# A change to a kernel

A Trainium2 kernel in Tile. Each change is traced through the code before it is run; then its result is given, and at the end why.

## The inputs

From the reference program:

~~~python
D_MODEL = 1024
BATCH = 1
SEQ = 512
DEPTH = 1
D_INNER = 2 * D_MODEL
SSD_HEAD_DIM = 64
SSD_HEADS = D_INNER // SSD_HEAD_DIM
SSD_GROUPS = 4
SSD_HEADS_PER_GROUP = SSD_HEADS // SSD_GROUPS
SSD_STATE = 128
CONV_WIDTH = 4
CHUNK = 128
XBC_WIDTH = D_INNER + 2 * SSD_GROUPS * SSD_STATE
DT_MIN = 0.001
DT_MAX = 0.1
POOL_WINDOWS = (2, 4, 8, 16)
POOL_GROUPS = len(POOL_WINDOWS)
POOL_WIDTH = D_MODEL
POOL_GROUP_WIDTH = POOL_WIDTH // POOL_GROUPS
N_BRANCHES = 2
D_FF = 4 * D_MODEL
N_MOD = 6
NORM_EPS = 1e-5
IN_SPLITS = (D_INNER,
             D_INNER + XBC_WIDTH,
             D_INNER + XBC_WIDTH + SSD_HEADS,
             D_INNER + XBC_WIDTH + SSD_HEADS + POOL_WIDTH)
IN_COLS = IN_SPLITS[-1] + N_BRANCHES * D_MODEL
ML_H = 4
ML_HD = D_MODEL // 8
ML_W = ML_H * ML_HD
ML_CONV = 4
ML_CHUNK = 64
ATT_H = 8
ATT_KV = 2
ATT_HD = 64
ATT_W = ATT_H * ATT_HD
WINDOW = 128
ATT_BLOCK = WINDOW
ROPE_THETA = 10000.0
MIX_W = ML_W + ATT_W
D_FF_2 = 2816
FFN_CONV = 3
def setup_inputs(seed=0):
    out = dict(first_inputs(seed))
    for name, value in second_inputs(seed + 1).items():
        if name != "x":
            out[name + "_2"] = value
    return out
def setup_inputs(seed=0):
    import zlib
    import numpy as np
    out = dict(_drawn_inputs(seed))
    spreads = {}
    factors = {'b_ada': 2.996,
     'conv_b': 8.0,
     'd_skip': 3.982,
     'ssd_norm_w': 3.702,
     'pre_mix_g_2': 4.133,
     'ml_conv_b_2': 64.0,
     'ml_i_b_2': 200.0,
     'ml_norm_g_2': 7.549,
     'attn_sinks_2': 4.611,
     'attn_norm_g_2': 4.135,
     'post_mix_g_2': 3.939,
     'pre_ffn_g_2': 2.952,
     'ffn_conv_b_2': 7.444,
     'post_ffn_g_2': 3.82}
    for name, (base, spread) in spreads.items():
        noise = np.random.default_rng([zlib.crc32(name.encode()), seed]).standard_normal(out[name].shape)
        drawn = base * np.exp(spread * noise) if base else spread * noise
        out[name] = __import__('jax').numpy.asarray(drawn.astype(out[name].dtype))
    for name, factor in factors.items():
        out[name] = (out[name] * factor).astype(out[name].dtype)
    return out
~~~

## The kernel

This version passes the check below. Parts that the changes do not touch are left out, as marked.

~~~python
from contextlib import ExitStack
import concourse.bass as bass
import concourse.tile as tile
from concourse import mybir
from concourse._compat import with_exitstack
F32 = mybir.dt.float32
F32R = mybir.dt.float32r
AF = mybir.ActivationFunctionType
ALU = mybir.AluOpType
AX = mybir.AxisListType
PSUM = bass.MemoryType.PSUM
P = 128
S = 512
D = 1024
NCH = 4
NEG = -1.0e30
C_ID, C_TRI, C_STR, C_LAST, C_NEG, C_ATT, C_CNT, C_COS, C_SIN = (
    0, 128, 256, 384, 512, 640, 896, 960, 1088)
C_W = 1216
@with_exitstack
def hybrid_kernel(
    ctx: ExitStack,
    tc: tile.TileContext,
    x, c, w_ada, b_ada, norm_mix_w, w_in, conv_w, conv_b, dt_bias, a_log, d_skip, ssd_norm_w,
    w_branch_ssd, pool_w, pool_scale, w_branch_pool, w_out, norm_mlp_w, w_up, w_down,
    norm_final_w, c_2, w_ada_2, b_ada_2, pre_mix_g_2, w_in_2, ml_conv_w_2, ml_conv_b_2,
    ml_i_b_2, ml_f_b_2, ml_norm_g_2, attn_sinks_2, attn_norm_g_2, w_out_2, post_mix_g_2,
    pre_ffn_g_2, w_up_2, ffn_conv_w_2, ffn_conv_b_2, w_down_2, post_ffn_g_2,
    consts,
    out,
):
    nc = tc.nc
    V, SC, G, PE = nc.vector, nc.scalar, nc.gpsimd, nc.tensor
    act = SC.activation
    dma = nc.sync.dma_start
    cp = ctx.enter_context(tc.tile_pool(name="cp", bufs=1))
    up = ctx.enter_context(tc.tile_pool(name="up", bufs=UB))
    wp = ctx.enter_context(tc.tile_pool(name="wp", bufs=WB))
    sp = ctx.enter_context(tc.tile_pool(name="sp", bufs=2))
    pp = ctx.enter_context(tc.tile_pool(name="pp", bufs=4, space=PSUM))
    def U(name, dt=F32):
        return up.tile([P, 512], dt, tag="u", name=name)
    def U129(name):
        return up.tile([P, 4, 129], F32, tag="u", name=name)
    def PS(name):
        return pp.tile([P, 512], F32, tag="ps", name=name)
    def PG(name):
        return pp.tile([P, 512], F32, tag="pg", name=name)
    def RAW(shape):
        return wp.tile(shape, F32, tag="raw", name="wraw", bufs=RB)
    def const(name, shape, dt=F32):
        return cp.tile(shape, dt, tag=name, name=name)
    def small(name, shape, dt=F32, bufs=2):
        return sp.tile(shape, dt, tag=name, name=name, bufs=bufs)
    def f(t):
        return t.bitcast(F32)
    def rows(a):
        if len(a.shape) == 1:
            return a.rearrange("(j p) -> j p", p=P)
        if len(a.shape) == 2:
            return a.rearrange("o (j p) -> (o j) p", p=P)
        return a.rearrange("o k (j p) -> (o k j) p", p=P)
    def stage(parts):
        raw = small("colraw", [P, P])
        o = 0
        for a in parts:
            dma(out=raw[o:o + a.shape[0]], in_=a)
            o += a.shape[0]
        return raw, o
    def columns(name, staged):
        raw, n = staged
        ps = PS("colps")
        PE.transpose(ps[:, 0:n], raw[0:n], ident[0:n, 0:n])
        t = const(name, [P, n])
        act(out=t, in_=ps[:, 0:n], func=AF.Copy)
        return t
    K = const("consts", [P, C_W])
    dma(out=K[:, 0:C_LAST], in_=consts[:, 0:C_LAST])
    stA = stage([rows(a) for a in (c, c_2, norm_mix_w, b_ada)])
    xa = x.rearrange("o (t p) (q n) -> p (o t) q n", p=P, n=512)
    X = []
    for t in range(NCH):
        row = []
        for q in range(2):
            u = U("x")
            dma(out=u, in_=xa[:, t, q])
            row.append(u)
        X.append(row)
    ident = K[:, C_ID:C_ID + P]
    tri = K[:, C_TRI:C_TRI + P]
    strict = K[:, C_STR:C_STR + P]
    last = K[:, C_LAST:C_LAST + P]
    ones = const("ones", [P, P])
    G.memset(ones, 1.0)
    mhalf = const("mhalf", [P, 16])
    G.memset(mhalf, -0.5)
    colA = columns("colA", stA)
    nm_col, ba_col = colA[:, 16:24], colA[:, 24:72]
    tc16 = small("tc16", [P, 16])
    act(out=tc16, in_=colA[:, 0:16], func=AF.Tanh, scale=0.5)
    csil = const("csil", [P, 16])
    V.scalar_tensor_tensor(out=csil, in0=tc16, scalar=1.0, in1=colA[:, 0:16], op0=ALU.add, op1=ALU.mult)
    V.tensor_scalar(out=csil, in0=csil, scalar1=0.5, scalar2=None, op0=ALU.mult)
    mod = [const("mod1", [P, 48]), const("mod2", [P, 48])]
    ada_w, bcol = [w_ada, w_ada_2], [ba_col, None]
    def ada_part(ci, srcs):
        n = len(srcs)
        kn = 8 // n
        acc = U("adacc2")[:, 0:n * P] if n > 1 else small("adacc", [P, P], bufs=ADB)
        for k0 in range(0, 8, kn):
            raw = RAW([P, kn, n * P])
            for i, col in enumerate(srcs):
                dma(out=raw[:, :, i * P:(i + 1) * P],
                    in_=ada_w[ci][0, k0 * P:(k0 + kn) * P, col * P:(col + 1) * P].rearrange("(k p) n -> p k n", p=P))
            for k in range(kn):
                s_ = csil[:, 8 * ci + k0 + k:8 * ci + k0 + k + 1]
                if k0 + k == 0:
                    V.tensor_scalar(out=acc, in0=raw[:, k], scalar1=s_, scalar2=None, op0=ALU.mult)
                else:
                    V.scalar_tensor_tensor(out=acc, in0=raw[:, k], scalar=s_, in1=acc, op0=ALU.mult, op1=ALU.add)
        def close():
            ps = PS("adaps")
            for i, col in enumerate(srcs):
                PE.matmul(ps[:, i:i + 1], lhsT=acc[:, i * P:(i + 1) * P], rhs=ones[:, 0:1], start=True, stop=True)
                V.tensor_tensor(out=mod[ci][:, col:col + 1], in0=ps[:, i:i + 1], in1=bcol[ci][:, col:col + 1], op=ALU.add)
        return close
    ada_todo = [(0, 16 + i) for i in range(8)] + [(0, 32 + i) for i in range(8)] + [(0, 24 + i) for i in range(8)] \
        + [(0, 40 + i) for i in range(8)] + [(1, i) for i in range(48)]
    pump_rate = [0, 0]
    ada_open = []
    def pump():
        pump_rate[1] += 1
        if ada_todo and pump_rate[0] and pump_rate[1] % pump_rate[0] == 0:
            ada_next()
    def ada_close(n):
        while len(ada_open) > n:
            ada_open.pop(0)()
    def ada_next(hold=False):
        if not hold:
            ada_close(1)
        elif len(ada_open) >= ADB - 2 or not ada_todo:
            return
        ci, col = ada_todo.pop(0)
        ada_open.append(ada_part(ci, [col]))
    def ada_until(ci, sec):
        while ada_todo and any(t == (ci, sec * 8 + i) for t in ada_todo for i in range(8)):
            ada_next()
        ada_close(0)
    def cols_to_rows(name, col):
        res = []
        for q in range(2):
            dg = U("dg")
            for j in range(4):
                V.tensor_scalar(out=dg[:, j * P:(j + 1) * P], in0=ident, scalar1=col[:, q * 4 + j:q * 4 + j + 1],
                                scalar2=None, op0=ALU.mult)
            ps = PS("rowps")
            PE.matmul(ps, lhsT=ones, rhs=dg, start=True, stop=True)
            t = U(name)
            act(out=t, in_=ps, func=AF.Copy)
            res.append(t)
        return res
    def gain_col(name, scale, w_col, n=8):
        t = const(name, [P, n])
        V.scalar_tensor_tensor(out=t, in0=scale, scalar=1.0, in1=w_col, op0=ALU.add, op1=ALU.mult)
        return t
    def hilo(raw, shape):
        hi = wp.tile(shape, F32R, tag="hi", name="whi")
        lo = wp.tile(shape, F32R, tag="lo", name="wlo")
        act(out=hi, in_=raw, func=AF.Copy)
        V.tensor_tensor(out=lo, in0=raw, in1=f(hi), op=ALU.subtract)
        return hi, lo
    def split_w(parts, kt=8):
        with tc.high_priority(offset=AHEAD):
            res = load_w(parts, kt)
        for _ in range(0, kt, 4):
            pump()
        return res
    def load_w(parts, kt):
        res = []
        for k0 in range(0, kt, 4):
            kn = min(4, kt - k0)
            raw = RAW([P, kn, 256])
            o = 0
            for a in parts:
                m = a.shape[-1]
                dma(out=raw[:, :, o:o + m], in_=a[k0 * P:(k0 + kn) * P].rearrange("(k p) n -> p k n", p=P))
                o += m
            hi, lo = hilo(raw[:, :, 0:o], [P, kn, o])
            res += [(hi[:, k], lo[:, k]) for k in range(kn)]
        return res
    def gemm_a(w, m, acts, n0=0, n1=S, ps=None):
        ps = ps or PG("ga")
        n = len(acts)
        i = 0
        for (wh, wl), (h, l) in zip(w, acts):
            for a, b in ((wh, h), (wh, l), (wl, h)):
                PE.matmul(ps[:, n0:n1], lhsT=a[:, m * P:(m + 1) * P], rhs=b[:, n0:n1], start=i == 0, stop=i == 3 * n - 1)
                i += 1
        return ps
# ... lines 200 to 202 left out
        held = []
        def mm(k, hi, lo, ts):
            h, l = acts[k]
            for t in ts:
                for j, (a, b) in enumerate(((h, hi), (h, lo), (l, hi))):
                    PE.matmul(pss[t][:, 0:ncols], lhsT=a[:, t * P:(t + 1) * P], rhs=b,
                              start=k == 0 and j == 0, stop=k == n - 1 and j == 2)
# ... lines 210 to 221 left out
    def gemm_full(wmat, acts, evac, tail=4, groups=((0, 1), (2, 3))):
        pss = [[PG("gb"), PS("gb")] for _ in range(NCH)]
        n = len(acts)
        tail = min(tail, n)
        held = []
        def mm(i, w, ts):
            for t in ts:
                h, l = (a[:, t * P:(t + 1) * P] for a in acts[i][1])
                for j, (a, b) in enumerate(((h, 0), (h, 1), (l, 0))):
                    for q in range(2):
                        PE.matmul(pss[t][q], lhsT=a, rhs=w[b][:, q * 512:(q + 1) * 512],
                                  start=i == 0 and j == 0, stop=i == n - 1 and j == 2)
        for i in range(n):
            k = acts[i][0]
            raw = RAW([P, 1024])
            dma(out=raw, in_=wmat[k * P:(k + 1) * P, :])
            w = hilo(raw, [P, 1024])
            if i % 2 and i < n - tail:
                ada_next(True)
            if i < n - tail:
                mm(i, w, range(NCH))
            else:
                mm(i, w, groups[0])
                held.append((i, w))
        evac(groups[0], pss)
        for ts in groups[1:]:
            for i, w in held:
                mm(i, w, ts)
            evac(ts, pss)
    def pair(name):
        return U(name + "h", F32R), U(name + "l", F32R)
    def split(src, p, scale=1.0):
        act(out=p[0], in_=src, func=AF.Copy)
        V.tensor_tensor(out=p[1], in0=src, in1=f(p[0]), op=ALU.subtract)
    def rsqrt(ss, n, eps, name):
        v = small(name + "v", [P, ss.shape[-1]])
        V.tensor_scalar(out=v, in0=ss, scalar1=1.0 / n, scalar2=eps, op0=ALU.mult, op1=ALU.add)
        r = small(name + "r", [P, ss.shape[-1]])
        G.tensor_tensor(out=r, in0=v, in1=mhalf[:, 0:ss.shape[-1]], op=ALU.pow)
        return r
    def row_ss(X, t):
        ss = small("nss", [P, 2], bufs=4)
        for q in range(2):
            j = U("njunk")
            act(out=j, in_=X[t][q], func=AF.Square, accum_out=ss[:, q:q + 1])
        s1 = small("ns1", [P, 1], bufs=4)
        V.tensor_tensor(out=s1, in0=ss[:, 0:1], in1=ss[:, 1:2], op=ALU.add)
        return s1
    def x_hat(X, t, r):
        row = []
        for q in range(2):
            u = U("nx")
            V.tensor_scalar(out=u, in0=X[t][q], scalar1=r, scalar2=None, op0=ALU.mult)
            row.append(u)
        return row
    def h_tile(xh, j, p, ts, gc, bc, on_act=False, bank=PS):
# ... lines 278 to 283 left out
        if on_act:
            act(out=tmp[:, 0:w], in_=ps[:, 0:w], func=AF.Identity, scale=gc, bias=bc)
            act(out=p[0][:, o], in_=tmp[:, 0:w], func=AF.Copy)
        else:
            act(out=p[0][:, o], in_=ps[:, 0:w], func=AF.Identity, scale=gc, bias=bc)
            V.tensor_scalar(out=tmp[:, 0:w], in0=ps[:, 0:w], scalar1=gc, scalar2=bc, op0=ALU.mult, op1=ALU.add)
        V.tensor_tensor(out=p[1][:, o], in0=tmp[:, 0:w], in1=f(p[0])[:, o], op=ALU.subtract)
    def norm_pair(X, H, ts, eps, gcol, bcol, bank=PS):
        xh = {}
        for t in ts:
            xh[t] = x_hat(X, t, rsqrt(row_ss(X, t), D, eps, "n"))
        for j in range(8):
            h_tile(xh, j, H[j], ts, gcol[:, j:j + 1], bcol[:, j:j + 1], bank=bank)
    def first_tiles(ws, acts):
        pss = [PG("ga") for _ in range(4)]
        for n0 in (0, 256):
            for i in range(4):
                gemm_a(ws[i // 2], i % 2, acts, n0, n0 + 256, pss[i])
        return pss
    def conv(ps, name, cols, taps, b):
        o = U(name)
        act(out=o, in_=ps, func=AF.Identity, scale=cols[taps - 1], bias=b)
        for d in range(1, taps):
            V.scalar_tensor_tensor(out=o[:, d:], in0=ps[:, 0:S - d], scalar=cols[taps - 1 - d],
                                   in1=o[:, d:], op0=ALU.mult, op1=ALU.add)
        return o
    def silu2(u):
        t = U("silt")
        act(out=t, in_=u, func=AF.Tanh)
        V.scalar_tensor_tensor(out=u, in0=t, scalar=1.0, in1=u, op0=ALU.add, op1=ALU.mult)
# ... lines 314 to 329 left out
    H = [pair("h") for _ in range(8)]
# ... lines 331 to 341 left out
        raw = RAW([P, 768])
# ... lines 343 to 347 left out
        hi, lo = hilo(raw, [P, 768])
# ... lines 349 to 365 left out
    def bcast_row(name, a):
        n = a.shape[-1]
        t = const(name, [P, n])
        dma(out=t, in_=a.rearrange("o n -> (o n)").partition_broadcast(P))
        return t
# ... lines 371 to 376 left out
    dma(out=gb_row[:, 4:8], in_=ml_f_b_2.rearrange("o n -> (o n)").partition_broadcast(P))
    nega = const("nega", [P, 32])
    act(out=nega, in_=alog_row, func=AF.Exp)
    V.tensor_scalar(out=nega, in0=nega, scalar1=-1.0, scalar2=None, op0=ALU.mult)
    dsk_col = const("dskc", [P, 16])
    V.tensor_copy(out=dsk_col[0:64], in_=dsk_row[0:64].rearrange("p (j r) -> p j r", r=2)[:, :, 0])
    V.tensor_copy(out=dsk_col[64:128], in_=dsk_row[64:128].rearrange("p (j r) -> p j r", r=2)[:, :, 1])
    ones_r = const("ones_r", [P, P], F32R)
    V.tensor_copy(out=ones_r, in_=ones)
    strict_r = const("strict_r", [P, P], F32R)
    V.tensor_copy(out=strict_r, in_=strict)
    ident_r = const("ident_r", [P, P], F32R)
    V.tensor_copy(out=ident_r, in_=ident)
    pend = []
    def later(fn):
        pend.append(fn)
    def settle(n=0):
        while len(pend) > n:
            pend.pop(0)()
    dtT = U("dtT")
    act(out=dtT[0:32], in_=fps[0][0:32], func=AF.Copy)
    def xbc_tile(ps, j, dst, key):
        src = U("xraw")
        act(out=src, in_=ps, func=AF.Copy)
        def finish():
            u = conv(src, "xs", [colB[:, k * 24 + j:k * 24 + j + 1] for k in range(4)], 4, colB[:, 96 + j:97 + j])
            silu2(u)
            dst[key] = u
        later(finish)
    XBC = {0: {}}
    xbc_tile(fps[1], 16, XBC[0], "B")
    xbc_tile(fps[2], 20, XBC[0], "C")
    for i in range(3):
        xbc_tile(fps[3 + i], i, XBC[0], i)
    w3 = wi[:, 2432:2560]
    def xbc_items(g):
        d = XBC.setdefault(g, {})
        st = {}
        def bc(m):
            if m == 0:
                st["w"] = split_w([wi[:, 4096 + g * P:4096 + (g + 1) * P], wi[:, 4608 + g * P:4608 + (g + 1) * P]])
            xbc_tile(gemm_a(st["w"], m, H), 16 + 4 * m + g, d, "BC"[m])
            settle(1)
        def xs_(i):
            if i % 2 == 0:
                st["w"] = split_w([wi[:, 2048 + g * 512 + i * P:2048 + g * 512 + (i + 2) * P]])
            xbc_tile(gemm_a(st["w"], i % 2, H), g * 4 + i, d, i)
            settle(1)
        return [lambda m=m: bc(m) for m in range(2)] + [lambda i=i: xs_(i) for i in range(4)]
    w = split_w([w3])
    xbc_tile(gemm_a(w, 0, H), 3, XBC[0], 3)
    settle(5)
    PT = [None] * 8
    def pool_in(ps, q, j):
        u = U("pu")
        act(out=u, in_=ps, func=AF.Copy)
        def finish():
            win = 2 << q
            s_ = u
            step = 1
            while step < win:
                n_ = U("pw")
                V.tensor_copy(out=n_[:, 0:step], in_=s_[:, 0:step])
                V.tensor_tensor(out=n_[:, step:], in0=s_[:, step:], in1=s_[:, 0:S - step], op=ALU.add)
                s_ = n_
                step *= 2
            V.tensor_tensor(out=s_[:, 0:16], in0=s_[:, 0:16], in1=K[:, C_CNT + q * 16:C_CNT + (q + 1) * 16], op=ALU.mult)
            V.scalar_tensor_tensor(out=s_[:, 16:], in0=s_[:, 16:], scalar=1.0 / win, in1=u[:, 16:],
                                   op0=ALU.mult, op1=ALU.subtract)
            V.tensor_tensor(out=s_[:, 0:16], in0=s_[:, 0:16], in1=u[:, 0:16], op=ALU.subtract)
            PT[j] = pair("p")
            split(s_, PT[j])
        later(finish)
    for q in (3, 2, 1, 0):
        w = split_w([wi[:, 5152 + q * 256:5152 + (q + 1) * 256]])
        for m in range(2):
            pool_in(gemm_a(w, m, H), q, 2 * q + m)
            settle(5)
    GP = []
    def pool_items(q):
        st = {}
        def gate(m):
            if m == 0:
                st["g"] = split_w([wi[:, 7200 + q * 256:7200 + (q + 1) * 256]])
                st["w"] = split_w([w_branch_pool[0, :, q * 256:(q + 1) * 256]])
            st[m] = U("gp")
            act(out=st[m], in_=gemm_a(st["g"], m, H), func=AF.Tanh, scale=0.5)
        def out_(m):
            t = st[m]
            V.scalar_tensor_tensor(out=t, in0=t, scalar=1.0, in1=gemm_a(st["w"], m, PW), op0=ALU.add, op1=ALU.mult)
            GP.append(t)
        return [it for m in range(2) for it in (lambda m=m: gate(m), lambda m=m: out_(m))]
    pool_early = pool_items(0) + pool_items(1)
    for i in (0, 2, 4, 6):
        pool_early[i]()
        settle(4 - i // 2)
    settle()
    ps = PS("dtps")
    for cc in range(NCH):
        PE.transpose(ps[:, cc * 32:(cc + 1) * 32], dtT[0:32, cc * P:(cc + 1) * P], ident[0:32, 0:32])
    y = U("dty")[:, 0:128]
    V.tensor_tensor(out=y.rearrange("p (c h) -> p c h", h=32), in0=ps[:, 0:128].rearrange("p (c h) -> p c h", h=32),
                    in1=dtb_row.unsqueeze(1).to_broadcast([P, 4, 32]), op=ALU.add)
    lp = log1p_exp_negabs(y, 128, "dt")
    dt = const("dt", [P, 128])
    V.scalar_tensor_tensor(out=dt, in0=y, scalar=0.0, in1=lp, op0=ALU.max, op1=ALU.add)
    a = const("a", [P, 128])
    V.tensor_tensor(out=a.rearrange("p (c h) -> p c h", h=32), in0=dt.rearrange("p (c h) -> p c h", h=32),
                    in1=nega.unsqueeze(1).to_broadcast([P, 4, 32]), op=ALU.mult)
    ahr = U("ahr", F32R)[:, 0:128]
    act(out=ahr, in_=a, func=AF.Copy)
    ah = const("ah", [P, 128])
    act(out=ah, in_=f(ahr), func=AF.Copy)
    al = const("al", [P, 128])
    V.tensor_tensor(out=al, in0=a, in1=ah, op=ALU.subtract)
    ps = PS("decps")
    PE.matmul(ps[:, 0:128], lhsT=strict, rhs=a, start=True, stop=True)
    PE.matmul(ps[:, 128:256], lhsT=ones, rhs=a, start=True, stop=True)
    dec = const("dec", [P, 256])
    act(out=dec, in_=ps[:, 0:256], func=AF.Exp)
    dS = const("dS", [P, 128])
    V.tensor_tensor(out=dS, in0=dec[:, 0:128], in1=dt, op=ALU.mult)
    cdec = dec[:, 128:256]
    PW = []
    for q in range(4):
        w = split_w([pool_w[0, q]], 2)
        for m in range(2):
            ps = gemm_a(w, m, PT[2 * q:2 * q + 2])
            sc = psc_col[:, 2 * q + m:2 * q + m + 1]
            p = pair("pw")
            act(out=p[0], in_=ps, func=AF.Copy, scale=sc)
            V.scalar_tensor_tensor(out=p[1], in0=ps, scalar=sc, in1=f(p[0]), op0=ALU.mult, op1=ALU.subtract)
            PW.append(p)
    for i in (1, 3, 5, 7):
        pool_early[i]()
    pump_rate[0] = 2
    hd = lambda t: t.rearrange("p (h d) -> p h d", d=64)
    YS = []
    def ssd_decay(g, cc, st):
        d = XBC[g]
        CA, xs = d["C"], [d[i] for i in range(4)]
        h0 = cc * 32 + g * 8
        cs = slice(cc * P, (cc + 1) * P)
        if cc == 0:
            BA = d["B"]
            ps = PS("btps")
            for k in range(NCH):
                PE.transpose(ps[:, k * P:(k + 1) * P], BA[:, k * P:(k + 1) * P], ident)
            st["BT"] = U("BT")
            act(out=st["BT"], in_=ps, func=AF.Copy)
            ps = PS("scps")
            for k in range(NCH):
                PE.matmul(ps[:, k * P:(k + 1) * P], lhsT=BA[:, k * P:(k + 1) * P], rhs=CA[:, k * P:(k + 1) * P],
                          start=True, stop=True)
            st["scm"] = U("scm")
            V.tensor_tensor(out=st["scm"].rearrange("p (c l) -> p c l", l=P), in0=ps.rearrange("p (c l) -> p c l", l=P),
                            in1=tri.unsqueeze(1).to_broadcast([P, 4, P]), op=ALU.mult)
            st["prev"] = None
            yield
        scm = st["scm"]
        ps = PS("xtps")
        for j in range(4):
            PE.transpose(ps[:, j * P:(j + 1) * P], xs[j][:, cs], ident)
        xdt = U("xdt")
        V.tensor_tensor(out=hd(xdt), in0=hd(ps), in1=dt[:, h0:h0 + 8].unsqueeze(2).to_broadcast([P, 8, 64]), op=ALU.mult)
        xdd = None
        if cc < 3:
            xdd = U("xdd")
            V.tensor_tensor(out=hd(xdd), in0=hd(ps), in1=dS[:, h0:h0 + 8].unsqueeze(2).to_broadcast([P, 8, 64]), op=ALU.mult)
        M, CE = [], []
        for q in range(2):
            yield
            mvh, mvl = U("mvh", F32R), U("mvl", F32R)
            for mv, src in ((mvh, ah), (mvl, al)):
                for i in range(4):
                    hh = h0 + q * 4 + i
                    act(out=mv[:, i * P:(i + 1) * P], in_=tri, func=AF.Copy, scale=src[:, hh:hh + 1])
            ps = PS("segps")
            PE.matmul(ps, lhsT=strict_r, rhs=mvh, start=True, stop=False)
            PE.matmul(ps, lhsT=strict_r, rhs=mvl, start=False, stop=True)
            E = U("E")
            act(out=E, in_=ps, func=AF.Exp)
            e3 = E.rearrange("p (h l) -> p h l", l=P)
            V.tensor_tensor(out=e3, in0=e3, in1=scm[:, cs].unsqueeze(1).to_broadcast([P, 4, P]), op=ALU.mult)
            M.append(E)
            if cc:
                ps = PS("acps")
                PE.matmul(ps, lhsT=ones_r, rhs=mvh, start=True, stop=False)
                PE.matmul(ps, lhsT=ones_r, rhs=mvl, start=False, stop=True)
                E = U("EC")
                act(out=E, in_=ps, func=AF.Exp)
                e3 = E.rearrange("p (h l) -> p h l", l=P)
                V.tensor_tensor(out=e3, in0=e3, in1=CA[:, cs].unsqueeze(1).to_broadcast([P, 4, P]), op=ALU.mult)
                CE.append(E)
        st[cc] = xdt, xdd, M, CE
        yield
    def ssd_out(g, cc, st):
        xs = [XBC[g][i] for i in range(4)]
        h0 = cc * 32 + g * 8
        cs = slice(cc * P, (cc + 1) * P)
        prev = st["prev"]
        xdt, xdd, M, CE = st.pop(cc)
        ps = PS("yps")
        for j in range(4):
            for r in range(2):
                hh = 2 * j + r
                PE.matmul(ps[r * 64:(r + 1) * 64, j * P:(j + 1) * P], lhsT=xdt[:, hh * 64:(hh + 1) * 64],
                          rhs=M[hh // 4][:, (hh % 4) * P:(hh % 4 + 1) * P], start=True, stop=cc == 0)
            if cc:
                for r in range(2):
                    hh = 2 * j + r
                    PE.matmul(ps[r * 64:(r + 1) * 64, j * P:(j + 1) * P], lhsT=prev[:, hh * 64:(hh + 1) * 64],
                              rhs=CE[hh // 4][:, (hh % 4) * P:(hh % 4 + 1) * P], start=False, stop=True)
        if cc < 3:
            ps2 = PS("stps")
            PE.matmul(ps2, lhsT=st["BT"][:, cs], rhs=xdd, start=True, stop=True)
            s_ = U("st")
            if cc == 0:
                act(out=s_, in_=ps2, func=AF.Copy)
            else:
                V.tensor_tensor(out=hd(s_), in0=hd(prev), in1=cdec[:, h0:h0 + 8].unsqueeze(2).to_broadcast([P, 8, 64]), op=ALU.mult)
                V.tensor_tensor(out=s_, in0=s_, in1=ps2, op=ALU.add)
# ... lines 599 to 612 left out
        V.tensor_tensor(out=sq[0], in0=sq[0], in1=sq[2], op=ALU.add)
        yield
        ps = PS("ssps")
        for cc in range(NCH):
            PE.matmul(ps[:, cc:cc + 1], lhsT=sq[0][:, cc * P:(cc + 1) * P], rhs=ones[:, 0:1], start=True, stop=True)
        r = rsqrt(ps[:, 0:4], P * len(tiles), eps, "g")
        dg = U("dg")
        for cc in range(NCH):
            V.tensor_scalar(out=dg[:, cc * P:(cc + 1) * P], in0=ident, scalar1=r[:, cc:cc + 1], scalar2=None, op0=ALU.mult)
        yield
        ps = PS("rbps")
        PE.matmul(ps, lhsT=ones, rhs=dg, start=True, stop=True)
        for j, t in enumerate(tiles):
            V.tensor_tensor(out=t, in0=t, in1=ps, op=ALU.mult)
            wc = wcol[:, j:j + 1]
            p = pair(name)
            act(out=p[0], in_=t, func=AF.Copy, scale=wc)
            V.scalar_tensor_tensor(out=p[1], in0=t, scalar=wc, in1=f(p[0]), op0=ALU.mult, op1=ALU.subtract)
            res.append(p)
        yield
    def z_items(g):
        st = {}
        def z(j):
            if j % 2 == 0:
                st["w"] = split_w([wi[:, g * 512 + j * P:g * 512 + (j + 2) * P]])
            ps = gemm_a(st["w"], j % 2, H)
            t = U("zt")
            act(out=t, in_=ps, func=AF.Tanh, scale=0.5)
            V.scalar_tensor_tensor(out=t, in0=t, scalar=1.0, in1=ps, op0=ALU.add, op1=ALU.mult)
            y_ = XBC[g][j]
            V.scalar_tensor_tensor(out=y_, in0=t, scalar=0.5, in1=y_, op0=ALU.mult, op1=ALU.mult)
        return [lambda j=j: z(j) for j in range(4)]
    def branch_items(g):
        st = {}
        def br(j):
            if j % 2 == 0:
                st["w"] = split_w([w_branch_ssd[0, g * 512:(g + 1) * 512, j * P:(j + 2) * P]], 4)
            ps = gemm_a(st["w"], j % 2, YT[g])
            if g == 0:
                u = U("ys")
                act(out=u, in_=ps, func=AF.Copy)
                YS.append(u)
            else:
                V.tensor_tensor(out=YS[j], in0=YS[j], in1=ps, op=ALU.add)
        return [lambda j=j: br(j) for j in range(8)]
    def gate_items(base, dst):
        st = {}
        def gate(j):
            if j % 2 == 0:
                st["w"] = split_w([wi[:, base + j * P:base + (j + 2) * P]])
            t = U("gate")
            act(out=t, in_=gemm_a(st["w"], j % 2, H), func=AF.Tanh, scale=0.5)
            dst.append(t)
        return [lambda j=j: gate(j) for j in range(8)]
    def norm_items(g):
        YT[g] = []
        return staged(rms_stages([XBC[g][j] for j in range(4)], 1e-5, ssdn_col[:, g * 4:g * 4 + 4], "y", YT[g]), 3)
    def weave(stages, items):
        total, done, items = sum(c_ for c_, _ in items), 0.0, list(items)
        for i, s_ in enumerate(stages):
            s_()
            while items and (i == len(stages) - 1 or done + 0.5 * items[0][0] <= total * (i + 1) / len(stages)):
                c_, it = items.pop(0)
                it()
                done += c_
    def costed(c_, items):
        return [(c_, it) for it in items]
    def take(items, share):
        total, done, res = sum(c_ for c_, _ in items), 0.0, []
        while items and done + 0.5 * items[0][0] <= total * share:
            done += items[0][0]
            res.append(items.pop(0))
        return res
    def staged(gen, n):
        return [lambda: next(gen) for _ in range(n)]
    YT, GS = {}, []
    sts = [{} for _ in range(4)]
    def decay_stages(k):
        g, cc = divmod(k, 4)
        if cc == 0:
            settle()
        return staged(ssd_decay(g, cc, sts[g]), 3 if cc else 4)
    for s_ in decay_stages(0):
        s_()
    late = pool_items(2) + pool_items(3)
    for g in range(4):
        fill = costed(5, xbc_items(g + 1) + late if g < 3 else gate_items(6176, GS))
        if g == 3:
            late, fill = [it for _, it in fill[4:]], fill[:4]
        else:
            late = []
        if g:
            n1, n2, n3 = costed(0, norm_items(g - 1))
            fill = costed(5, z_items(g - 1)) + [n1] + fill[:2] + [n2] + fill[2:4] + [n3] + fill[4:6] \
                + costed(2.5, branch_items(g - 1)) + fill[6:]
        for cc in range(NCH):
            k = g * 4 + cc
            stages = (decay_stages(k + 1) if k < 15 else []) + staged(ssd_out(g, cc, sts[g]), 2)
            weave(stages, take(fill, 1 / (4 - cc)))
        if g:
            del XBC[g - 1]
    ada_until(0, 2)
    GM = cols_to_rows("gm", mod[0][:, 16:24])
    MX = []
    def mix(q):
        V.scalar_tensor_tensor(out=GS[q], in0=GS[q], scalar=1.0, in1=YS[q], op0=ALU.add, op1=ALU.mult)
        V.tensor_tensor(out=GS[q], in0=GS[q], in1=GP[q], op=ALU.add)
        p = pair("mx")
        act(out=p[0], in_=GS[q], func=AF.Copy, scale=0.5)
        V.scalar_tensor_tensor(out=p[1], in0=GS[q], scalar=0.5, in1=f(p[0]), op0=ALU.mult, op1=ALU.subtract)
        MX.append(p)
    n1, n2, n3 = norm_items(3)
    for it in z_items(3) + [n1] + late[:2] + [n2] + late[2:3] + [n3] + late[3:]:
        it()
    for q, it in enumerate(branch_items(3)):
        it()
        mix(q)
    ada_until(0, 4)
    ada_until(0, 3)
    g_f = gain_col("gc_f", mod[0][:, 32:40], nf_col)
    sh_f = mod[0][:, 24:32]
    X = [[None, None] for _ in range(NCH)]
    for t in range(NCH):
        for q in range(2):
            X[t][q] = U("x")
            dma(out=X[t][q], in_=xa[:, t, q])
    H = [pair("h") for _ in range(8)]
    def evac_mix(ts, pss):
        for t in ts:
            for q in range(2):
                tmp = U("tmp")
                V.tensor_tensor(out=tmp, in0=pss[t][q], in1=GM[q], op=ALU.mult)
                V.tensor_tensor(out=X[t][q], in0=X[t][q], in1=tmp, op=ALU.add)
        norm_pair(X, H, ts, 1e-5, g_f, sh_f)
    gemm_full(w_out[0], list(enumerate(MX)), evac_mix)
    pump_rate[0] = 1
    X3, H2 = [[None, None] for _ in range(NCH)], []
    for half in range(2):
        HID = []
        def hidden(ps):
            r = U("relu")
            act(out=r, in_=ps, func=AF.Relu)
            V.tensor_tensor(out=r, in0=r, in1=r, op=ALU.mult)
            p = pair("hid")
            split(r, p)
            HID.append(p)
        for q in range(8):
            c0 = half * 2048 + q * 256
            w = split_w([w_up[0, :, c0:c0 + 256]])
            if half == 0 and q == 0:
                wf = w
                continue
            if half == 0 and q == 1:
                for ps in first_tiles([wf, w], H):
                    hidden(ps)
                continue
            for m in range(2):
                hidden(gemm_a(w, m, H))
        if half == 0:
            ada_until(0, 5)
            GF = cols_to_rows("gf", mod[0][:, 40:48])
        else:
            ada_until(1, 0)
            ada_until(1, 1)
            gc1 = gain_col("gc1", mod[1][:, 8:16], pm_col)
            sh1 = mod[1][:, 0:8]
            NF = []
            for q in range(2):
                u = U("nf")
# ... lines 782 to 798 left out
    H = H2
    w2 = w_in_2[0]
    GT = const("GT", [P, 32])
    Qr = [U("q") for _ in range(NCH)]
    KV = [U("kv") for _ in range(NCH)]
    def ev1(t, ps):
        V.tensor_tensor(out=GT[:, t * 8:(t + 1) * 8], in0=ps[:, 0:8], in1=gb_row, op=ALU.add)
        act(out=Qr[t][:, 0:504], in_=ps[:, 8:512], func=AF.Copy)
    def ev2(t, ps):
        V.tensor_copy(out=Qr[t][:, 504:512], in_=ps[:, 0:8])
        act(out=KV[t][:, 0:256], in_=ps[:, 8:264], func=AF.Copy)
    gemm_b(w2, H, 2048, 512, ev1, ((0, 1), (2, 3)))
    gemm_b(w2, H, 2560, 264, ev2)
    gf = small("gf", [P, 16], bufs=1)
    gi = small("gi", [P, 16], bufs=1)
    gt3 = GT.rearrange("p (c e) -> p c e", e=8)
    V.tensor_copy(out=gi.rearrange("p (c h) -> p c h", h=4), in_=gt3[:, :, 0:4])
# ... lines 816 to 827 left out
    LS, FT, MT = U("LS"), U("FT"), U("MT")
# ... lines 829 to 837 left out
    V.tensor_copy(out=mtok, in_=ps[:, 0:16])
    mnt = small("mnt", [P, 16], bufs=1)
    V.tensor_scalar(out=mnt, in0=mtok, scalar1=-1.0, scalar2=None, op0=ALU.mult)
    expm = const("expm", [P, 16])
# ... lines 842 to 846 left out
    PE.matmul(ps[:, 48:64], lhsT=last, rhs=mtok, start=True, stop=True)
    mnew = small("mnew", [P, 20], bufs=1)
    V.memset(mnew[:, 0:4], 0.0)
    V.tensor_copy(out=mnew[:, 4:20], in_=ps[:, 48:64])
    ew = small("ew", [P, 48], bufs=1)
    V.tensor_tensor(out=ew[:, 0:16], in0=ps[:, 0:16], in1=mnew[:, 0:16], op=ALU.add)
    V.tensor_tensor(out=ew[:, 0:16], in0=ew[:, 0:16], in1=mtok, op=ALU.subtract)
# ... lines 854 to 859 left out
    KS = 128.0 ** -0.5
# ... lines 861 to 866 left out
    QK = []
    VX = [U129("vx") for t in range(NCH)]
    OG = [U("og") for _ in range(NCH)]
    def qk_pair(q):
        w = split_w([w2[:, q * 256:(q + 1) * 256]])
        for m in range(2):
            j = q * 2 + m
            cols = [colC[:, k * 8 + j:k * 8 + j + 1] for k in range(4)]
            u = conv(gemm_a(w, m, H), "qk", cols, 4, colC[:, 32 + j:33 + j])
            silu2(u)
            QK.append(u)
    def evv(t, ps):
        act(out=VX[t][:, :, 0:128], in_=ps.rearrange("p (h d) -> p h d", d=P), func=AF.Copy)
        V.memset(VX[t][:, :, 128:129], 1.0)
    def evo(t, ps):
        act(out=OG[t], in_=ps, func=AF.Tanh, scale=0.5)
        V.tensor_scalar(out=OG[t], in0=OG[t], scalar1=0.5, scalar2=0.5, op0=ALU.mult, op1=ALU.add)
    QT = [U("qT") for _ in range(4)]
    KT = [U("kT") for _ in range(2)]
    OA = [U("oa") for _ in range(4)]
# ... lines 887 to 889 left out
        def rope(src, n, dst1, dst2):
            rc, rs = U("rc"), U("rs")
            s3 = src.rearrange("p (h d) -> p h d", d=32)
            c3 = rc[:, 0:n * 64].rearrange("p (h d) -> p h d", d=32)
            q3 = rs[:, 0:n * 64].rearrange("p (h d) -> p h d", d=32)
            V.tensor_tensor(out=c3, in0=s3, in1=cos.unsqueeze(1).to_broadcast([P, 2 * n, 32]), op=ALU.mult)
            V.tensor_tensor(out=q3, in0=s3, in1=sin.unsqueeze(1).to_broadcast([P, 2 * n, 32]), op=ALU.mult)
            c4 = rc[:, 0:n * 64].rearrange("p (h e d) -> p h e d", e=2, d=32)
            q4 = rs[:, 0:n * 64].rearrange("p (h e d) -> p h e d", e=2, d=32)
            for o1, o2 in zip(dst1, dst2):
                V.tensor_tensor(out=o1, in0=c4[:, :, 0], in1=q4[:, :, 1], op=ALU.subtract)
                V.tensor_tensor(out=o2, in0=c4[:, :, 1], in1=q4[:, :, 0], op=ALU.add)
# ... lines 902 to 916 left out
    def att_stages(b):
        k0 = (b - 1) * P if b else 0
        nk = 2 * P if b else P
        mo = C_ATT if b else C_ATT + P
        mx = small("amx", [P, 8])
        sm = {}
        for hq in range(2):
# ... lines 924 to 937 left out
            yield
        nm = small("anm", [P, 8])
        V.scalar_tensor_tensor(out=nm, in0=mx, scalar=0.125, in1=sink_row, op0=ALU.mult, op1=ALU.max)
        es = small("aes", [P, 8])
        V.tensor_tensor(out=es, in0=sink_row, in1=nm, op=ALU.subtract)
        V.tensor_scalar(out=nm, in0=nm, scalar1=-1.0, scalar2=None, op0=ALU.mult)
        act(out=es, in_=es, func=AF.Exp)
        den = small("aden", [P, 8])
        for h in range(8):
            u = sm[h]
# ... lines 948 to 977 left out
    HM = [U("hm") for _ in range(NCH)]
    blk = ident[0:4, 0:4].unsqueeze(2).to_broadcast([4, 4, P])
    mst = {"C": None}
    def ml_stages(cc):
        Cst = mst["C"]
        cs = slice(cc * P, (cc + 1) * P)
        MV = U("MV")
# ... lines 985 to 999 left out
        E = U("mE")
# ... lines 1001 to 1006 left out
        if cc < 3:
# ... lines 1008 to 1015 left out
            for i in range(2):
# ... lines 1017 to 1021 left out
                if cc == 0:
                    act(out=Cn[:, i * 2:i * 2 + 2], in_=p3, func=AF.Copy)
                else:
                    for r_ in range(2):
                        h = i * 2 + r_
# ... lines 1027 to 1049 left out
        yield
        dn = small("mdn", [P, 4])
        for i in range(2):
            V.scalar_tensor_tensor(out=dn[:, i * 2:i * 2 + 2], in0=tot[i][:, :, 128], scalar=-1.0,
                                   in1=tot[i][:, :, 128], op0=ALU.mult, op1=ALU.max)
        V.tensor_tensor(out=dn, in0=dn, in1=expm[:, cc * 4:cc * 4 + 4], op=ALU.max)
        V.reciprocal(out=dn, in_=dn)
        ss = small("mss", [P, 4])
        for h in range(4):
            j_ = U("mjunk")
# ... lines 1060 to 1069 left out
    def evac_att(q):
        def ev(t, ps):
            part[t][q] = U("wpart")
            act(out=part[t][q], in_=ps, func=AF.Copy)
        return ev
# ... lines 1075 to 1090 left out
    def post(src, t, GG, before=None):
        if before is not None:
            for q in range(2):
                V.tensor_tensor(out=before[t][q], in0=src[t][q], in1=before[t][q], op=ALU.add)
            src = before
        r = rsqrt(row_ss(src, t), D, 1e-6, "n")
        for q in range(2):
            y = U("py")
            V.scalar_tensor_tensor(out=y, in0=src[t][q], scalar=r, in1=GG[q], op0=ALU.mult, op1=ALU.mult)
            V.tensor_tensor(out=X[t][q], in0=X[t][q], in1=y, op=ALU.add)
    A = [staged(att_stages(b), 5) for b in range(4)]
    M = [staged(ml_stages(cc), 4) for cc in range(4)]
    def run(*stages):
        for s_ in stages:
            s_()
    AT = []
# ... lines 1107 to 1119 left out
    gemm_b(w2, H, 1024, 512, evv)
    run(A[3][0], A[3][1], A[2][3], A[2][4], A[3][2])
    run(M[0][0])
    gemm_b(w2, H, 1536, 512, evo)
    run(A[3][3], A[3][4], M[0][1], M[1][0], n_att[0], M[0][2], M[1][1], n_att[1], M[0][3], M[2][0], n_att[2])
    gemm_b(wo2[512:1024], AT, 0, 512, evac_att(0))
    run(M[1][2], M[2][1], M[1][3], M[3][0], M[2][2])
    ml_rows(0)
    gemm_b(wo2[512:1024], AT, 512, 512, evac_att(1))
    run(M[3][1], M[2][3], M[3][2])
    ada_until(1, 2)
    ada_until(1, 4)
    ada_until(1, 3)
    sc2 = mod[1][:, 32:40]
    gc2 = gain_col("gc2", sc2, pf_col)
    sh2 = mod[1][:, 24:32]
    g1_col = const("g1_col", [P, 8])
    V.tensor_tensor(out=g1_col, in0=mod[1][:, 16:24], in1=pmix_col, op=ALU.mult)
    G1 = cols_to_rows("g1", g1_col)
    run(M[3][3])
    ml_rows(1)
    H = [pair("h") for _ in range(8)]
    wo = []
    for k in range(4):
        raw = RAW([P, 1024])
        dma(out=raw, in_=wo2[k * P:(k + 1) * P, :])
        wo.append(hilo(raw, [P, 1024]))
    for ts, bank in (((0, 1), PG), ((2, 3), PS)):
        pss = {t: [bank("go"), bank("go")] for t in ts}
        for k in range(4):
            for t in ts:
                h, l = (a_[:, t * P:(t + 1) * P] for a_ in MT2[k])
                for j, (a_, b_) in enumerate(((h, 0), (h, 1), (l, 0))):
                    for q in range(2):
                        PE.matmul(pss[t][q], lhsT=a_, rhs=wo[k][b_][:, q * 512:(q + 1) * 512],
                                  start=k == 0 and j == 0, stop=k == 3 and j == 2)
        for t in ts:
            post(pss, t, G1, part)
        norm_pair(X, H, ts, 1e-6, gc2, sh2, bank)
    pump_rate[0] = 2
    def ffn_cols(j):
        return [colD[:, j:j + 1], colD[:, 44 + j:45 + j], colE[:, j:j + 1]], colE[:, 44 + j:45 + j]
    acts = []
    def hidden2(i, psg, psv):
        cols, b = ffn_cols(i)
        gg = conv(psg, "gg", cols, 3, b)
        act(out=gg, in_=gg, func=AF.Gelu_apprx_tanh)
        cols, b = ffn_cols(22 + i)
        vv = conv(psv, "vv", cols, 3, b)
        V.tensor_tensor(out=gg, in0=gg, in1=vv, op=ALU.mult)
        p = pair("f")
        split(gg, p)
        acts.append((i, p))
    part = [[None, None] for _ in range(NCH)]
    def evac_part(ts, pss):
        for t in ts:
            for q in range(2):
                part[t][q] = U("py")
                act(out=part[t][q], in_=pss[t][q], func=AF.Copy)
    for i in range(22):
        if i == 11:
            gemm_full(w_down_2[0], acts, evac_part)
            acts = []
        w = split_w([w_up_2[0, :, i * P:(i + 1) * P], w_up_2[0, :, 2816 + i * P:2816 + (i + 1) * P]])
        if i == 0:
            wf = w
        elif i == 1:
            pss = first_tiles([wf, w], H)
            hidden2(0, pss[0], pss[1])
            hidden2(1, pss[2], pss[3])
        else:
            hidden2(i, gemm_a(w, 0, H), gemm_a(w, 1, H))
    ada_until(1, 5)
    g2_col = const("g2_col", [P, 8])
    V.tensor_tensor(out=g2_col, in0=mod[1][:, 40:48], in1=pffn_col, op=ALU.mult)
    G2 = cols_to_rows("g2", g2_col)
    def evac_out(ts, pss):
        for t in ts:
            post(pss, t, G2, part)
            for q in range(2):
                dma(out=out[0, t * P:(t + 1) * P, q * 512:(q + 1) * 512], in_=X[t][q])
    gemm_full(w_down_2[0], acts, evac_out, groups=((0, 1), (2,), (3,)))
AHEAD = 0
UB = 64
ADB = 10
WB = 5
RB = 4
_INS = ['x', 'c', 'w_ada', 'b_ada', 'norm_mix_w', 'w_in', 'conv_w', 'conv_b', 'dt_bias', 'a_log', 'd_skip',
        'ssd_norm_w', 'w_branch_ssd', 'pool_w', 'pool_scale', 'w_branch_pool', 'w_out', 'norm_mlp_w', 'w_up',
        'w_down', 'norm_final_w', 'c_2', 'w_ada_2', 'b_ada_2', 'pre_mix_g_2', 'w_in_2', 'ml_conv_w_2',
        'ml_conv_b_2', 'ml_i_b_2', 'ml_f_b_2', 'ml_norm_g_2', 'attn_sinks_2', 'attn_norm_g_2', 'w_out_2',
        'post_mix_g_2', 'pre_ffn_g_2', 'w_up_2', 'ffn_conv_w_2', 'ffn_conv_b_2', 'w_down_2', 'post_ffn_g_2']
def shape_constants():
    import numpy as np
    k = np.zeros((P, C_W), np.float32)
    r = np.arange(P)
    k[:, C_ID:C_ID + P] = np.eye(P)
    k[:, C_TRI:C_TRI + P] = r[:, None] <= r[None, :]
    k[:, C_STR:C_STR + P] = r[:, None] > r[None, :]
    k[P - 1, C_LAST:C_LAST + P] = 1.0
    k[:, C_NEG:C_NEG + P] = np.where(r[None, :] < r[:, None], NEG, 0.0)
    k[:, C_ATT:C_ATT + P] = np.where(r[None, :] > r[:, None], 0.0, NEG)
    k[:, C_ATT + P:C_ATT + 2 * P] = np.where(r[None, :] <= r[:, None], 0.0, NEG)
    for q in range(4):
        k[:, C_CNT + q * 16:C_CNT + (q + 1) * 16] = 1.0 / np.minimum(np.arange(1, 17), 2 << q)
    inv = np.float32(10000.0) ** (-np.arange(32, dtype=np.float32) / np.float32(32))
    ang = np.arange(S, dtype=np.float32)[:, None] * inv[None, :].astype(np.float32)
    k[:, C_COS:C_COS + P] = np.cos(ang).reshape(4, P, 32).transpose(1, 0, 2).reshape(P, P)
    k[:, C_SIN:C_SIN + P] = np.sin(ang).reshape(4, P, 32).transpose(1, 0, 2).reshape(P, P)
    return k
def kernel(**inputs):
    import numpy as _np
    import concourse.bacc as _bacc
    import concourse.tile as _tile
    from concourse import mybir as _mybir
    from concourse.bass_utils import run_bass_kernel_spmd as _run
    nc = _bacc.Bacc("TRN2", target_bir_lowering=False, num_devices=1)
    arrays, args = {}, []
    given = [(n, _np.ascontiguousarray(inputs[n])) for n in _INS] + [("consts", shape_constants())]
    for name, arr in given:
        arrays[f"in_{name}_dram"] = arr
        args.append(nc.dram_tensor(f"in_{name}_dram", arr.shape, _mybir.dt.from_np(arr.dtype), kind="ExternalInput").ap())
    out = nc.dram_tensor("out_0_dram", (1, S, D), F32, kind="ExternalOutput").ap()
    with _tile.TileContext(nc) as tc:
        hybrid_kernel(tc, *args, out)
    res = _run(nc, [arrays], core_ids=[0])
    return res.results[0]["out_0_dram"]
~~~

## The check

Each version is built for the chip and then run in the instruction-level simulator with its race detector on. The run must end, and the outputs must be finite and agree with the reference within bounds. A version can fail by a data race, a semaphore race, a deadlock, NaN or inf, wrong values, a read of memory that it has not written, or a refusal by the build. The simulator fills memory that was never written with NaN and refuses most reads of bytes that still belong to an earlier tile. Tile gives a tile its slot at its first write; tiles of one tag take their slots in the order in which the code first writes them, while other ready work may be reordered; a deadlock over slots is found when the kernel is built. The race detector takes semaphore waits and drains, with what follows from them, as order. Queue order serves between TensorE's matmuls and transposes, except in the row-tile case below; on another engine it does not order a compute instruction's write after an earlier compute instruction's read, whatever the distance. It also counts as data races, when nothing orders them, two engines on one PSUM bank and 32-partition quadrant, reads included; two matmuls from different row tiles of one tiling mode into one bank and quadrant; and two Pool instructions in which different Q7 cores both read or both write the same 16 partitions, the cores being counted from each operand's start partition. A wait on an engine's compute instruction covers its earlier compute instructions. Most reads of SBUF or PSUM bytes last written under another tensor's name are refused, padding included.

## Change 1, to the kernel above

~~~diff
--- before.py
+++ after.py
@@ -106,7 +106,7 @@
     def ada_part(ci, srcs):
         n = len(srcs)
         kn = 8 // n
-        acc = U("adacc2")[:, 0:n * P] if n > 1 else small("adacc", [P, P], bufs=ADB)
+        acc = small("adacc2", [P, 2 * P]) if n > 1 else small("adacc", [P, P], bufs=ADB)
         for k0 in range(0, 8, kn):
             raw = RAW([P, kn, n * P])
             for i, col in enumerate(srcs):
@@ -458,18 +458,20 @@
         def gate(m):
             if m == 0:
                 st["g"] = split_w([wi[:, 7200 + q * 256:7200 + (q + 1) * 256]])
-                st["w"] = split_w([w_branch_pool[0, :, q * 256:(q + 1) * 256]])
             st[m] = U("gp")
             act(out=st[m], in_=gemm_a(st["g"], m, H), func=AF.Tanh, scale=0.5)
         def out_(m):
+            if m == 0:
+                st["w"] = split_w([w_branch_pool[0, :, q * 256:(q + 1) * 256]])
             t = st[m]
             V.scalar_tensor_tensor(out=t, in0=t, scalar=1.0, in1=gemm_a(st["w"], m, PW), op0=ALU.add, op1=ALU.mult)
             GP.append(t)
         return [it for m in range(2) for it in (lambda m=m: gate(m), lambda m=m: out_(m))]
-    pool_early = pool_items(0) + pool_items(1)
-    for i in (0, 2, 4, 6):
-        pool_early[i]()
-        settle(4 - i // 2)
+    outs = [pool_items(q) for q in range(4)]
+    for q in range(4):
+        for m in range(2):
+            outs[q][2 * m]()
+            settle(4 - q)
     settle()
     ps = PS("dtps")
     for cc in range(NCH):
@@ -507,8 +509,8 @@
             act(out=p[0], in_=ps, func=AF.Copy, scale=sc)
             V.scalar_tensor_tensor(out=p[1], in0=ps, scalar=sc, in1=f(p[0]), op0=ALU.mult, op1=ALU.subtract)
             PW.append(p)
-    for i in (1, 3, 5, 7):
-        pool_early[i]()
+    for it in (outs[0][1], outs[0][3], outs[1][1], outs[1][3]):
+        it()
     pump_rate[0] = 2
     hd = lambda t: t.rearrange("p (h d) -> p h d", d=64)
     YS = []
@@ -694,7 +696,7 @@
         return staged(ssd_decay(g, cc, sts[g]), 3 if cc else 4)
     for s_ in decay_stages(0):
         s_()
-    late = pool_items(2) + pool_items(3)
+    late = [outs[2][1], outs[2][3], outs[3][1], outs[3][3]]
     for g in range(4):
         fill = costed(5, xbc_items(g + 1) + late if g < 3 else gate_items(6176, GS))
         if g == 3:
@@ -1201,7 +1203,7 @@
     gemm_full(w_down_2[0], acts, evac_out, groups=((0, 1), (2,), (3,)))
 AHEAD = 0
 UB = 64
-ADB = 10
+ADB = 6
 WB = 5
 RB = 4
 _INS = ['x', 'c', 'w_ada', 'b_ada', 'norm_mix_w', 'w_in', 'conv_w', 'conv_b', 'dt_bias', 'a_log', 'd_skip',
~~~

### Trace

1. Hunks in order.
- Hunk 1: for `n > 1`, `acc` becomes `small("adacc2", [P, 2 * P])`, a new tag in pool `sp` with bufs 2, in place of a slice of a tag `u` tile.
- Hunk 2: the `w_branch_pool` load moves from `gate(0)` to `out_(0)`. All eight gates now run early, and `settle` takes new arguments. It touches tags `raw` (4 slots), `hi`/`lo` (5 each), `u` (64) and PSUM tag `pg` (4).
- Hunk 3: the four early `out_` items are called through `outs`.
- Hunk 4: `late` shrinks from 8 items to the 4 `out_` items of q=2,3.
- Hunk 5: `ADB` goes from 10 to 6: the slots of tag `adacc` and the hold limit in `ada_next`.

2. Hunk 1, shape. Printed calls use `ada_part(ci, [col])`, so n=1. Any call with n>1 lies in the omitted lines 314 to 365. For n=2, kn=4 and `raw[:, k]` is [128, 256], equal to the new `acc`. `close` reads `acc[:, i*P:(i+1)*P]` for i=0,1, columns 0 to 255, all written at `k0 + k == 0` by `V.tensor_scalar(out=acc, ...)`. The tag has two slots; whether more than two such parts are open before a `close` is decided in the omitted lines. Space: the new tag adds 2 × 1024 bytes and `adacc` gives back 4 × 512 bytes, a net change of 0 per partition.

3. Hunk 5, slots of `adacc`. Can more than 6 be live? With hold, `ada_next` returns when `len(ada_open) >= ADB - 2` = 4, so the list reaches at most 4. Without hold, `ada_close(1)` leaves one open and one is added. A closed `acc` is released after its matmul. The worst count is 4 open, two under the 6 slots. In `gemm_full` all 8 PSUM tiles are held and the hold path calls no `close`, so it asks for no bank. Columns skipped stay in `ada_todo`, and `ada_until` computes them before each printed read of `mod`.

4. Hunk 2, weight slots. `split_w` with kt=8 makes two `hi` and two `lo` tiles, with 5 slots per tag. `st["g"]` is read by `gate(0)` and `gate(1)`, now adjacent, so each q holds 2 slots briefly; q+1 takes 2 more, 4 of 5. `st["w"]` is written in `out_(0)` and read in `out_(0)` and `out_(1)`. In hunk 3 the order `outs[0][1], outs[0][3], outs[1][1], outs[1][3]` puts each `out_(0)` first, after `PW` has its 8 pairs. Each call of `pool_items` has its own `st`, so `st[m]` and `st["w"]` are set before use.

5. Hunk 2, `settle`. After the pool loop `pend` holds 5 finishers: pool tiles j=5, 2, 3, 0, 1. For q=0, `settle(4)` runs j=5, then nothing; q=1 runs j=2; q=2 runs j=3; q=3 runs j=0; the closing `settle()` runs j=1. All of `PT` is filled before `gemm_a(w, m, PT[2*q:2*q+2])`.

6. Hunk 4, order in `fill` at g=0. `fill` is 6 xbc items and 4 late items, cost 5 each, total 50. cc=0: `take` with share 1/4 has limit 12.5; tests 2.5, 7.5, 12.5 pass, 3 items. cc=1: total 35, limit 11.67, 2 items. cc=2: total 25, limit 12.5, 3 items: `xs_(3)`, `outs[2][1]`, `outs[2][3]`. cc=3: `outs[3][1]`, `outs[3][3]`. The xbc weights are finished before `outs[2][1]` loads its own. `GP` is appended in the order q=0..3, m=0,1, matching `GP[q]` in `mix`. `late` is then cleared, and rebuilt from gate items at g=3.

7. Tag `u` is where lifetimes grow. The four `gp` tiles of q=2,3 are now written before the dt section and live until `mix`. Does the count of tiles that cannot be released pass 64? Long-lived at the start of the `PW` loop:
- `H`: 8 pairs = 16, read by later GEMMs.
- `XBC[0]`: B, C, 0..3 = 6, read in the SSD part.
- `PT`: 8 pairs = 16.
- `gp`: 8 now, 4 before.
- First `X`: 8 tiles. Printed code reloads `X` before `evac_mix`; their last read is in the omitted lines 314 to 365.
Without `X` the sum is 46, against 42 before.

8. The `PW` loop by hand. Trip q=0 writes pairs for m=0 (48) and m=1; `PT[0]`, `PT[1]` are released once the m=1 matmuls end, which needs no new `u` slot, so 46 + 4 − 4 = 46. Every trip is the same: a peak of 48 to 50. After q=3 the live set is 16 + 6 + 16 (`PW`) + 8 = 46. Before the loop, the last finisher j=1 holds `pu`, one `pw`, and its pair is inside the 16: 48, plus `dtT` 49. The dt section adds `dty`, `ahr` and whatever `log1p_exp_negabs` takes, whose lines are omitted. About a dozen slots stay free.

9. The g=0 loop. `PW` stays live until `outs[3][3]` in both versions. Base: `H` 16, `XBC[0]` 6, `PW` 16, `gp` 8 = 46. `decay_stages(0)` adds `BT`, `scm`, `xdt`, `xdd`, two `E` = 52, with `mvh`, `mvl` passing: 54.
- cc=0: decay k=1 adds `xdt`, `xdd`, 2 `E`, 2 `EC` = 58, plus mv 2 = 60. Weave limits are 3, 6, 9, 12, 15: `bc(0)` after stage 0, `bc(1)` after stage 2. `bc(0)` adds one `xraw` = 61. `bc(1)` comes after the mv tiles are read: 59 + `xraw` 60, + `xs` 61, + `silt` 62, then back to 60. `ssd_out` adds `st` = 61 and frees chunk 0's four tiles = 57; its tail is omitted. `xs_(0)` leaves 58.
- cc=1: decay k=2 adds 6 + 2 mv; items run after stage 1 (limit 4) and stage 3. At stage 1: 58 + 2 + 2 mv + `E` + `EC` = 64, and the mv pair frees after the matmuls: 62.

10. Continuing cc=1 from 62 held tiles. These are 46 base, `BT`, `scm`, `st`, chunk 1's six (55), XBC[1] B, C and the pending `xraw` of `xs_(0)` (58), and chunk 2's `xdt`, `xdd`, `E`, `EC` (62). `xs_(1)` writes `xraw` (63); `settle(1)` runs the finisher: `conv` writes `xs` (64). The old `xraw` is released after the conv's reads, 63, so `silt` fits at 64 and leaves 63. Stage 2 then writes `mvh` (64) and needs `mvl`, the 65th. What could free a slot? `mvh` is also read by `PE.matmul(ps, lhsT=ones_r, rhs=mvh, ...)`, and by the first `segps` matmul; both need only `mvh`, so a reordering scheduler could run them and release it: `mvl` takes that slot (64), frees after its matmuls (63), `E` 64, and `EC` needs a 65th slot. Chunk 1's tiles free in `ssd_out(0,1)`: `xdt`, `M`, `CE` are read by the `yps` matmuls into tag `ps`, whose tile is written after `segps` and `acps`; with 4 slots `yps` and `stps` can still get banks.

11. That escape corrects the suspicion of step 10: `yps` matmuls read ready tiles and need no `u` slot, and other ready work may be reordered. They release `xdt`, 2 `M`, 2 `CE`. The `ps` slots: `acps` waits on `EC`, earlier `ps` tiles are all read, so `yps` gets a slot. `EC` is then written. At cc=2 the old version reached the same 8 `gp` tiles by its end, so later counts converge; cc=2 starts near 59 and passes 64 on paper, leaning on the same escape, with `ada` closes also taking `ps` slots.

12. Weighing. No new race or unwritten read appears. The riskiest place is tag `u` at g=0, cc=1 and 2, where code-order demand passes 64 and progress rests on `PE.matmul(ps[r*64:(r+1)*64, ...], lhsT=xdt..., rhs=M...)` running ahead. In cc=2, stage 1 needs `xdt`, `xdd`, mv from about 59 held, while `yps` must follow both `segps`/`acps` tiles of stage 2 in tag order, and those need `mvh`, `mvl` of stage 2, which follow `xs_(2..3)` tiles in `u` order: 59 + 4 (stage 0–1) = 63, `xs_(3)` net +1 = 64, and stage 2's `mvh` finds no slot. Nothing earlier in order frees one, so the forecast is a slot deadlock found at build.

Verdict before the run: it deadlocks (chance of passing: 22 in 100).

### Result

The version passed the check.

## Why change 1 passed

A near version deadlocked:

~~~text
DeadlockException: Deadlock detected!
Tile whi_1337 (needed by I-1339, InstActivation from kernel.py::169) is waiting for a slot of tag 'hi' of pool 'wp' (bufs=5); all of that tag's slots are held by whi_1146, whi_1152, whi_1240, whi_1246, whi_1331.
Tile wraw_1426 (needed by I-1427, InstDMACopy from kernel.py::186) is waiting for a slot of tag 'raw' of pool 'wp' (bufs=4); all of that tag's slots are held by wraw_1335, wraw_1408, wraw_1414, wraw_1420.
If the tiles on a line above must be live at the same time, raise bufs= for their tag or give some of them another tag.
  line 1244, in kernel: with _tile.TileContext(nc) as tc:
~~~

From that version to this one:

~~~diff
--- before.py
+++ after.py
@@ -459,8 +459,9 @@
             if m == 0:
                 st["g"] = split_w([wi[:, 7200 + q * 256:7200 + (q + 1) * 256]])
-                st["w"] = split_w([w_branch_pool[0, :, q * 256:(q + 1) * 256]])
             st[m] = U("gp")
             act(out=st[m], in_=gemm_a(st["g"], m, H), func=AF.Tanh, scale=0.5)
         def out_(m):
+            if m == 0:
+                st["w"] = split_w([w_branch_pool[0, :, q * 256:(q + 1) * 256]])
             t = st[m]
             V.scalar_tensor_tensor(out=t, in0=t, scalar=1.0, in1=gemm_a(st["w"], m, PW), op0=ALU.add, op1=ALU.mult)
~~~

The point most likely to break is tag `hi` of pool `wp`, which has 5 slots. By the check's rule, tiles of one tag take their slots in the code order of their first writes, and these weight tiles hold their slot until their last read.

`split_w` with kt=8 makes two `hi` tiles. `st["w"]` is read only in `out_`, against `PW`, and `PW` needs the later `split_w([pool_w[0, q]], 2)`. Moving the `w_branch_pool` load into `out_(0)` places it after `PW` exists, so the eight early gates hold only short-lived weights.

The near version kept that load in `gate(0)` with all four q early. That asks for 8 tiles that cannot be released before `PW`. Its message fits: whi_1146, whi_1152, whi_1240 and whi_1246 are the branch weights of q=0 and q=1, whi_1331 the first of q=2, and whi_1337 the sixth tile, which finds no slot. The numbering bears this out: wraw_1335 feeds whi_1337, and the next `raw` tiles, wraw_1408 to wraw_1426, are the four loads of the next `gate(0)`. So whi_1337 is the last load of its own `gate(0)`, a branch weight. The `raw` wait follows from it. That deadlock was found at build, so no program existed.

The original kernel had the same line but ran only q=0 and q=1 early: 4 tiles held and one slot left for `pool_w`.

Tag `u` is tight at g=0 but builds. Behaviour on a chip: not run.

The trace in hindsight. Step 12 went wrong: "59 + 4 (stage 0–1) = 63, `xs_(3)` net +1 = 64". At cc=2 the decay stages belong to chunk 3, and `if cc < 3: xdd = U("xdd")` makes no `xdd` there. The count is 59 + 3 + 1 = 63, so stage 2's `mvh` gets slot 64. From there the escape of steps 10 and 11 likely applies: `mvh` frees after its two matmuls, `segps` and `acps` are written, and `yps` may follow and release chunk 2's tiles (schedule not shown by any run).

Steps 9 and 10 also kept `XBC[0]["B"]` live. `BA = d["B"]` is read only under `if cc == 0`, so their counts are one too high, and cc=1 fits in 64 provided the `segps` and `acps` matmuls of stage 2 free `mvh` and `mvl` before `E` is written. `xs_(2)` runs in cc=1 and `xs_(3)` after stage 0 of cc=2. Step 11 was wrong that the old version held 8 `gp` tiles by the end of cc=2: its 14 items split 4, 3, 4, 3, so it held 7 there and wrote the eighth in cc=3. Step 4 closed the `hi` risk correctly.

To carry over. When a change lengthens tile lifetimes in a shared tag, count live tiles by each tile's last read and by the conditions that create it, such as `if cc < 3`, before forecasting a slot deadlock on a margin of one. For a weight load moved earlier, count how many such tiles wait on a later tile of the same tag.
